# A change to a kernel

A Trainium2 kernel in raw Bass. Each change is traced through the code before it is run; then its result is given, and at the end why.

## The inputs

From the reference program:

~~~python
D_MODEL = 1024
BATCH = 1
SEQ = 1024
DEPTH = 1
N_META = 16
EPS = 1e-6
MLA_HEADS = 8
Q_LORA_RANK = 384
KV_LORA_RANK = 256
QK_NOPE_DIM = 128
QK_ROPE_DIM = 64
V_HEAD_DIM = 128
MLA_WIDTH = MLA_HEADS * V_HEAD_DIM
ROPE_THETA = 10000.0
Q_BLOCK = 128
HGRN_KEY_DIM = 128
HGRN_HEADS = D_MODEL // HGRN_KEY_DIM
HGRN_VAL_DIM = D_MODEL // HGRN_HEADS
HGRN_K_WIDTH = HGRN_HEADS * HGRN_KEY_DIM
HGRN_V_WIDTH = HGRN_HEADS * HGRN_VAL_DIM
CHUNK = 64
SUB_CHUNK = 16
N_SUB = CHUNK // SUB_CHUNK
HGRN_PAD = CHUNK - N_META
D_FF = -(-8 * D_MODEL // (3 * 256)) * 256
IN_SIZES = [Q_LORA_RANK, KV_LORA_RANK, QK_ROPE_DIM,
            HGRN_K_WIDTH, HGRN_K_WIDTH, HGRN_K_WIDTH, HGRN_V_WIDTH, HGRN_V_WIDTH,
            D_MODEL, D_MODEL]
IN_WIDTH = int(sum(IN_SIZES))
IN_SPLIT = [int(v) for v in np.cumsum(IN_SIZES)[:-1]]
kernel_name = "hybrid_mla_hgrn2_gated_encoder"
_drawn_inputs = setup_inputs
def setup_inputs(seed: int = 0) -> dict:
    key = jax.random.key(seed)
    ks = jax.random.split(key, 20)
    f32 = jnp.float32
    nrm = lambda k, shape, fan_in: jax.random.normal(k, shape, f32) * fan_in ** -0.5
    gain = lambda k, shape: 1.0 + 0.02 * jax.random.normal(k, shape, f32)
    return {
        "x": jax.random.normal(ks[0], (BATCH, SEQ, D_MODEL), f32),
        "meta_tokens": jax.random.normal(ks[1], (N_META, D_MODEL), f32),
        "g_mix_pre": gain(ks[2], (DEPTH, D_MODEL)),
        "w_in": nrm(ks[3], (DEPTH, D_MODEL, IN_WIDTH), D_MODEL),
        "g_cq": gain(ks[4], (DEPTH, Q_LORA_RANK)),
        "g_ckv": gain(ks[5], (DEPTH, KV_LORA_RANK)),
        "w_uq": nrm(ks[6], (DEPTH, Q_LORA_RANK, MLA_HEADS * (QK_NOPE_DIM + QK_ROPE_DIM)), Q_LORA_RANK),
        "w_ukv": nrm(ks[7], (DEPTH, KV_LORA_RANK, MLA_HEADS * (QK_NOPE_DIM + V_HEAD_DIM)), KV_LORA_RANK),
        "lb_logits": 0.1 * jax.random.normal(ks[8], (DEPTH + 1, 2, HGRN_K_WIDTH), f32),
        "g_hgrn": gain(ks[9], (DEPTH, HGRN_VAL_DIM)),
        "w_o": nrm(ks[10], (DEPTH, D_MODEL, D_MODEL), D_MODEL),
        "g_mix_post": gain(ks[11], (DEPTH, D_MODEL)),
        "g_ffn_pre": gain(ks[12], (DEPTH, D_MODEL)),
        "w_gate": nrm(ks[13], (DEPTH, D_MODEL, D_FF), D_MODEL),
        "w_up": nrm(ks[14], (DEPTH, D_MODEL, D_FF), D_MODEL),
        "w_down": nrm(ks[15], (DEPTH, D_FF, D_MODEL), D_FF),
        "g_ffn_post": gain(ks[16], (DEPTH, D_MODEL)),
    }
def setup_inputs(seed=0):
    import zlib
    import numpy as np
    out = dict(_drawn_inputs(seed))
    spreads = {}
    factors = {'meta_tokens': 2.798,
     'g_cq': 8.0,
     'g_ckv': 8.0,
     'lb_logits': 22.475,
     'g_hgrn': 25.128,
     'g_mix_post': 3.428,
     'g_ffn_pre': 3.474,
     'g_ffn_post': 17.473}
    for name, (base, spread) in spreads.items():
        noise = np.random.default_rng([zlib.crc32(name.encode()), seed]).standard_normal(out[name].shape)
        drawn = base * np.exp(spread * noise) if base else spread * noise
        out[name] = __import__('jax').numpy.asarray(drawn.astype(out[name].dtype))
    for name, factor in factors.items():
        out[name] = (out[name] * factor).astype(out[name].dtype)
    return out
~~~

## The kernel

This version passes the check below. Parts that the changes do not touch are left out, as marked.

~~~python
from contextlib import ExitStack
import numpy as np
import concourse.bass as bass
from concourse import mybir
F32 = mybir.dt.float32
F32R = mybir.dt.float32r
U32 = mybir.dt.uint32
ACT = mybir.ActivationFunctionType
ALU = mybir.AluOpType
AX = mybir.AxisListType
P = 128
D = 1024
SEQ = 1024
META = 16
L = SEQ + META
# ... lines 16 to 20 left out
HEADS = 8
# ... lines 22 to 30 left out
HALF = 512
GC = HALF // CH
TT = SEQ // P
# ... lines 34 to 46 left out
        self.sem, self.per = sem, per
    def wait(self, eng, at, k, lag=0):
        n = at.count(self.per, k, lag)
        if at.j is None and n <= 0:
            return
        assert at.j is not None or n > 0
        eng.wait_ge(self.sem, n)
# ... lines 54 to 76 left out
def normalize_and_values(nc, t, hn_hi, hn_lo, weights):
    with ExitStack() as c:
        def sb(name, shape, dt=F32):
            return c.enter_context(nc.sbuf_tensor(name, shape, dt))
# ... lines 81 to 87 left out
        stage = [t.values_h[:, 2 * i:2 * i + 2, :].rearrange("p a b -> p (a b)") for i in range(2)]
# ... lines 89 to 93 left out
        BANKS = 7
        bank = [c.enter_context(nc.psum_tensor(f"n_bank{i}", [P, HALF], F32)) for i in range(BANKS)]
        sum_bank = c.enter_context(nc.psum_tensor("n_sums", [P, HALF], F32))
        sem = t.sem
# ... lines 98 to 106 left out
        v_done, v_copied = sem("v_done"), sem("v_copied")
        v_out = t.v_out = [sem(f"v_out{i}") for i in range(2)]
# ... lines 109 to 120 left out
        with nc.Block() as block:
            @block.sync
            def _(sp):
# ... lines 124 to 142 left out
                for n, (part, tile) in enumerate(units):
                    rows = P if tile < TT else META
# ... lines 145 to 153 left out
            def _(act):
# ... lines 155 to 176 left out
                def evict(n):
                    part, tile = units[n]
                    rows = P if tile < TT else META
# ... lines 180 to 241 left out
            def _(dve):
# ... lines 243 to 247 left out
                def add(k):
# ... lines 249 to 305 left out
            def _(pe):
# ... lines 307 to 312 left out
                def token_sums():
                    pe.wait_ge(consts_in, 16)
                    pe.wait_ge(added, KT - 1)
                    for tile in range(UNITS):
                        rows = P if tile < TT else META
# ... lines 318 to 362 left out
        self.after = [sum(len(x) for x in chunks[:s + 1]) for s in range(6)]
# ... lines 364 to 393 left out
def hgrn_heads(nc, t, hn_hi, hn_lo, weights):
    with ExitStack() as c:
        def sb(name, shape, dt=F32):
            return c.enter_context(nc.sbuf_tensor(name, shape, dt))
# ... lines 398 to 408 left out
        values = t.values_h
# ... lines 410 to 413 left out
        waited = sb("waited", [P, 1])
        scan_mask = sb("scan_mask", [P, L], mybir.dt.uint8)
        bank = [c.enter_context(nc.psum_tensor(f"h_bank{i}", [P, HALF], F32)) for i in range(8)]
# ... lines 417 to 452 left out
        with nc.Block() as block:
# ... lines 454 to 582 left out
            def _(dve):
# ... lines 584 to 656 left out
                def states(h, i):
# ... lines 658 to 665 left out
                    for u in us:
# ... lines 667 to 672 left out
                        dve.scalar_tensor_tensor(out=state[dd][:, to, :], in0=state[dd][:, ch, :],
                                                 scalar=decay[dd][:, ch:ch + 1], in1=u_bank[:, u * P:(u + 1) * P],
                                                 op0=ALU.mult, op1=ALU.add).then_inc(state_done.sem, 1)
                        event += 1
                    assert event == STATE_AFTER[i]
                def keep(h, i):
# ... lines 679 to 693 left out
                    if dd == BWD:
                        kept.wait(dve, h, i + 1)
                        dve.tensor_tensor(scores[:], scores[:], diagonal[:], ALU.add).then_inc(scores_done.sem, 1)
# ... lines 697 to 727 left out
            def _(pe):
# ... lines 729 to 758 left out
                def inside(h, i):
# ... lines 760 to 769 left out
                    for span in (128, 64):
                        half = span // 2
# ... lines 772 to 800 left out
                def project(p, h, s):
                    made = projections(p)
                    w_lo_done.wait(pe, p, s + 1)
                    for i, (a, w) in enumerate(made.chunks[s]):
                        e = made.first(s) + i
                        same = [x for x in range(e) if made.banks[x] == made.banks[e]]
                        if same:
                            proj_copied.wait(pe, p, same[-1] + 1)
                        else:
                            last_use = max(x for x in range(N_PROJ) if OF_HEAD.banks[x] == made.banks[e])
                            proj_copied.wait(pe, p, last_use + 1, lag=1)
                        out = bank[made.banks[e]][:, 0:w]
                        for k in range(KT):
                            last = three(pe, out, w_hi[s % 2][:, k, :], w_lo[s % 2][:, k, :], hn_hi[:, k, a:a + w],
                                         hn_lo[:, k, a:a + w], k == 0, k == KT - 1)
                            if k == KT - 1:
                                last.then_inc(proj_done.sem, 1)
                            if h is not None:
                                for at, name, j in PE_STEPS:
                                    if at == e * KT + k:
                                        steps[name](h, j)
                steps = {"turn": turn, "updates": updates, "inside": inside, "outputs": outputs,
                         "norm_sum": norm_sum}
                def both(p, h):
                    if h is not None and h.j is None and h.base == 0:
                        pe.wait_ge(zeroed, 2)
                    for s in range(6):
                        project(p, h, s)
# ... lines 829 to 833 left out
LK = (TT + 1) * P
TAIL = HALF // 2
HEAD = L - TAIL
KEYS = [(0, 384), (384, HEAD - 384), (HEAD, TAIL)]
# ... lines 838 to 843 stand in the diff
            return memory.enter_context(t.nc.sbuf_tensor(name, shape, dt))
        def signal(name, per):
            return Signal(semaphores.enter_context(t.nc.semaphore(name)), per)
        self.mixed_first = sb("mixed_first", [P, KT, HALF])
        with ExitStack() as place:
            self.mixed_parts = {x: place.enter_context(t.nc.sbuf_tensor(f"mixed_first_{x}", [P, KT, HALF], F32R))
                                for x in ("hi", "lo")}
        self.parts = {(n, x): sb(f"{n}_{x}", [P, k, w], F32R)
# ... lines 852 to 865 stand in the diff
        aw_raw, aw_hi, aw_lo, aw_in, aw_hi_done, aw_lo_done = lat.weights
        TILES = [("ckv", 0), ("ckv", 1), ("cq", 0), ("cq", 1), ("cq", 2)]
        width = {"ckv": L, "cq": SEQ, "kr": L}
        chunks = {"ckv": CHUNKS3, "cq": CHUNKS2}
        raw = {x: t.raw[:, s * L:s * L + width[x[0]]] for s, x in enumerate(LATENTS)}
        square = {x: sb(f"l_square_{x[0]}{x[1]}", [P, width[x[0]]]) for x in TILES}
        rs = {n: sb(f"rs_{n}", [P, width[n]]) for n in ("ckv", "cq")}
        hi, lo = ({n: lat.parts[n, x] for n in ("ckv", "cq")} for x in ("hi", "lo"))
        turned = sb("kr_turned", [P, L])
        bank = [c.enter_context(nc.psum_tensor(f"l_bank{i}", [P, HALF], F32)) for i in range(8)]
        sum_banks = {"cq": bank[3:5], "ckv": bank[5:8]}
        sem = t.sem
# ... lines 878 to 884 left out
        v_done, v_copied = sem("mv_done"), sem("mv_copied")
        v_out = lat.values_out
        units = [(half, tile) for half in range(2) for tile in range(TT + 1)]
        BY_DVE = [("ckv", 1), ("cq", 2)]
        with nc.Block() as block:
            @block.sync
            def _(sp):
                sp.dma_start(w_raw[0][:], t.d["w_v"][0]).then_inc(w_in[0], 16)
                sp.dma_start(lat.table[:], t.d["rope"]).then_inc(table_in, 16)
                sp.dma_start(w_raw[1][:], t.d["w_v"][1]).then_inc(w_in[1], 16)
                sp.dma_start(aw_raw[:], t.d["w_head"][0]).then_inc(aw_in.sem, 16)
                for n, (half, tile) in enumerate(units):
# ... lines 897 to 903 stand in the diff
                    pool.memset(part[:, :, L:].bitcast(F32), 0.0).then_inc(padded, 1)
                for b in range(2):
# ... lines 906 to 912 left out
            def _(act):
                def weight_hi(b):
                    act.wait_ge(w_in[b], 16)
                    act.copy(w_hi[b][:], w_raw[b][:]).then_inc(w_hi_done, 1)
                def rms(n, tiles):
                    act.wait_ge(summed[n], 1)
                    for i, (a, w) in enumerate(chunks[n]):
# ... lines 920 to 925 left out
                    act.activation(hi[n][:, i, 0:width[n]], raw[n, i], ACT.Copy,
                                   scale=t.gain(n, i)).then_inc(hi_done[n], 1)
# ... lines 928 to 936 stand in the diff
                    if x == ("ckv", 0):
                        act.preload_act_table_set("natural_log_exp_and_others")
# ... lines 939 to 943 left out
                for u in range(len(units)):
# ... lines 945 to 949 left out
                    if u == 6:
                        for x, (a, w) in enumerate(KEYS):
                            act.wait_ge(folded, x + 1)
                            act.copy(lat.kr[:, key_at(a, w)], bank[x][:, 0:w]).then_inc(hi_done["kr"], 1)
                    if u == 8:
                        act.wait_ge(aw_in.sem, 16)
                        act.copy(aw_hi[:], aw_raw[:]).then_inc(aw_hi_done.sem, 1)
            @block.vector
            def _(dve):
# ... lines 959 to 961 left out
                dve.tensor_tensor(turned[:], raw["kr", 0], lat.table[:], ALU.mult).then_inc(turned_done, 1)
# ... lines 963 to 972 left out
                for x, (a, w) in enumerate(KEYS):
                    dve.wait_ge(hi_done["kr"], x + 1)
                    low = slice(P - ROPE, P)
                    dve.tensor_tensor(lat.kr[low, key_at(a, w)], bank[x][low, 0:w],
                                      lat.kr[low, key_at(a, w)].bitcast(F32), ALU.subtract).then_inc(lo_done["kr"], 1)
            @block.tensor
            def _(pe):
# ... lines 980 to 993 left out
                for u, (half, tile) in enumerate(units):
                    if tile == 0:
                        pe.wait_ge(w_lo_done, half + 1)
                    if u >= 3:
                        pe.wait_ge(v_copied, u - 2)
# ... lines 999 to 1003 left out
def attention_heads(nc, t, weights, lat, used):
    with ExitStack() as c:
        def sb(name, shape, dt=F32):
            return c.enter_context(nc.sbuf_tensor(name, shape, dt))
        rec = [sb(f"rec{i}", [P, HALF]) for i in range(2)]
        mixed_second = sb("mixed_second", [P, HALF])
# ... lines 1010 to 1019 left out
        TILES, QS = TT + 1, HALF // P
# ... lines 1021 to 1033 left out
        s_bank = [c.enter_context(nc.psum_tensor(f"a_scores{i}", [P, 2 * HALF], F32)) for i in range(2)]
        bank = [c.enter_context(nc.psum_tensor(f"a_bank{i}", [P, HALF], F32)) for i in range(4)]
        tail_bank, turn_bank, o_bank = bank[0], bank[1:3], bank[3]
        first, second = s_bank[0][:, 0:HALF], s_bank[0][:, HALF:2 * HALF]
        PIECES = [("k", 2 * QT, KVT, ckv, a, w, out) for (a, w), out in zip(KEYS, (first, second, tail_bank[:]))]
# ... lines 1039 to 1041 left out
        NP_ = len(PIECES)
        OF_SEGMENT = (range(5), range(5, 7))
        BY_ACT = [i for i, piece in enumerate(PIECES) if not piece[0].startswith("rope")]
# ... lines 1045 to 1048 left out
        piece_done, piece_hi, piece_read = (signal("a_piece", NP_), signal("a_piece_hi", len(BY_ACT)),
                                            signal("a_read", NP_))
        fold_done, fold_hi, fold_lo = signal("fold_done", 2), signal("fold_hi", 2), signal("fold_lo", 2)
        head_done, s_done = signal("s_head_done", 2 * QS), signal("s_done", 2 * QS)
# ... lines 1053 to 1058 left out
        mixed_out = signal("mixed_out", 16)
        first_hi, first_lo = t.sem("mixed_first_hi"), t.sem("mixed_first_lo")
        def iterations(eng, both):
            both(At(0), None)
            both(At(1), At(0))
            with eng.Fori(0, HEADS // 2 - 1) as j:
                both(At(2, j, 2), At(1, j, 2))
                both(At(3, j, 2), At(2, j, 2))
            both(None, At(HEADS - 1))
# ... lines 1068 to 1071 left out
        with nc.Block() as block:
            @block.sync
            def _(sp):
                for s in used:
                    sp.sem_clear(s)
                def both(p, h):
                    if p is not None:
                        v_hi_done.wait(sp, p, 1, lag=1)
# ... lines 1080 to 1087 stand in the diff
                                     t.d_mv[0:META, TT, bass.ts(hp, P)]).then_inc(v_in.sem, 16)
                    if h is not None:
                        hh = h.index()
                        for i in range(2):
                            mix_done.wait(sp, h, i + 1, lag=1)
                            cols = slice(i * HALF, (i + 1) * HALF)
                            sp.dma_start(gate[i][:], dram_head(t.d_ga, hh)[:, cols]).then_inc(gate_in[i].sem, 16)
                            sp.dma_start(rec[i][:], dram_head(t.d_r, hh)[:, cols]).then_inc(gate_in[i].sem, 16)
                    if p is not None:
# ... lines 1097 to 1103 stand in the diff
            @block.gpsimd
            def _(pool):
                pool.memset(minus_scale[:], -SM_SCALE).then_inc(cleared, 1)
                pool.wait_ge(cleared, 1)
                pool.memset(v_raw[:, TT, :], 0.0).then_inc(cleared, 1)
                pool.wait_ge(cleared, 2)
                for half in range(2):
                    pool.memset(q_rope["lo", half][ROPE:P, :].bitcast(F32), 0.0).then_inc(cleared, 1)
                pool.wait_ge(cleared, 4)
                def weights(at, k):
                    w_hi_done.wait(pool, at, k)
                    pool.tensor_tensor(w_lo[:], w_raw[:], w_hi[:].bitcast(F32), ALU.subtract
                                       ).then_inc(w_lo_done.sem, 1)
                def values(p):
                    par = p.base % 2
                    v_hi_done.wait(pool, p, 1)
                    pool.tensor_tensor(v["lo", par][:], v_raw, v["hi", par][:].bitcast(F32), ALU.subtract
                                       ).then_inc(v_lo_done.sem, 1)
                def both(p, h):
                    for which, (cur, nxt) in enumerate(segments(p, h)):
                        if p is not None:
                            if which == 0:
# ... lines 1126 to 1132 stand in the diff
                            pool.tensor_tensor(mixed(x, i), mixed(x, i), rec[i][:].unsqueeze(1), ALU.add
                                               ).then_inc(mix_done.sem, 1)
                iterations(pool, both)
            @block.scalar
            def _(act):
                def weights(at, k):
                    w_in.wait(act, at, 16 * k)
                    piece_done.wait(act, at, NP_ * (k - 1))
                    act.copy(w_hi[:], w_raw[:]).then_inc(w_hi_done.sem, 1)
                def piece(p, i):
                    name, _, _, _, a, w, src = PIECES[i]
                    if name == "k":
                        par = p.base % 2
                        piece_done.wait(act, p, i + 1)
                        s_done.wait(act, p, 0, lag=1)
                        act.copy(k_nope["hi", par][:, key_at(a, w)], src[:, 0:w]).then_inc(piece_hi.sem, 1)
                        return
                    half = int(name[-1])
                    s_done.wait(act, p, (half + 1) * QS, lag=1)
                    piece_done.wait(act, p, i + 1)
                    act.copy(q_nope["hi", half][:], src).then_inc(piece_hi.sem, 1)
                def fold_high(p, half):
                    fold_done.wait(act, p, half + 1)
                    act.copy(q_rope["hi", half][:], o_bank[:]).then_inc(fold_hi.sem, 1)
                def values(p):
                    par = p.base % 2
                    v_in.wait(act, p, 32)
                    pv_done.wait(act, p, 0, lag=1)
                    act.copy(v["hi", par][:], v_raw).then_inc(v_hi_done.sem, 1)
                def softmax(nxt, j):
                    x, i = nxt
                    e = i * QS + j
                    shift_done.wait(act, x, e + 1)
                    turn_done.wait(act, x, (i + 1) * TILES, lag=1)
                    act.activation(prob[i][:, j, 0:HEAD], s_bank[j % 2][:, 0:HEAD], ACT.Exp,
                                   bias=shift[i][:, j:j + 1], scale=SM_SCALE, accum_out=sums[i][:, j:j + 1])
                    act.activation(prob[i][:, j, HEAD:L], tail_bank[:, j % 2 * TAIL:(j % 2 + 1) * TAIL], ACT.Exp,
                                   bias=shift[i][:, j:j + 1], scale=SM_SCALE,
                                   accum_out=sums_tail[i][:, j:j + 1]).then_inc(exp_done.sem, 1)
                def high(cur, k):
# ... lines 1173 to 1176 left out
                    act.copy(turned_hi[k % RING][:], turn_bank[k % 2][:]).then_inc(p_hi.sem, 1)
                act.preload_act_table_set("natural_log_exp_and_others")
                def split_high(k):
                    if k == 0:
                        piece_done.wait(act, At(HEADS - 1), NP_)
                    mix_done.wait(act, At(k), 1)
                    act.copy(lat.mixed_parts["hi"][:, k, :], lat.mixed_first[:, k, :]).then_inc(first_hi, 1)
                def segment(cur, nxt, p, which):
                    last = p is None
                    if p is not None:
                        for i in OF_SEGMENT[which]:
                            if i in BY_ACT:
                                piece(p, i)
# ... lines 1190 to 1192 left out
                    if p is not None:
                        fold_high(p, which)
                    for j in range(QS):
# ... lines 1196 to 1199 left out
                        if nxt is not None:
                            softmax(nxt, j)
                        if j == 1 and p is not None:
                            if which == 0:
                                values(p)
                            else:
# ... lines 1206 to 1212 stand in the diff
            @block.vector
            def _(dve):
                def piece(p, i):
                    name, _, _, _, a, w, src = PIECES[i]
                    if i in BY_ACT:
                        piece_hi.wait(dve, p, BY_ACT.index(i) + 1)
                    if name == "k":
                        par = p.base % 2
                        dve.tensor_tensor(k_nope["lo", par][:, key_at(a, w)], src[:, 0:w],
                                          k_nope["hi", par][:, key_at(a, w)].bitcast(F32),
                                          ALU.subtract).then_inc(piece_read.sem, 1)
                        return
                    half = int(name[-1])
                    if name.startswith("nope"):
                        dve.tensor_tensor(q_nope["lo", half][:], src, q_nope["hi", half][:].bitcast(F32),
                                          ALU.subtract).then_inc(piece_read.sem, 1)
                    else:
                        piece_done.wait(dve, p, i + 1)
                        fold_done.wait(dve, p, half)
                        dve.tensor_tensor(q_turned[:], src, table[:, a:a + w],
                                          ALU.mult).then_inc(piece_read.sem, 1)
                def fold_low(p, half):
                    fold_hi.wait(dve, p, half + 1)
                    dve.tensor_tensor(q_rope["lo", half][0:ROPE, :], o_bank[0:ROPE, :],
                                      q_rope["hi", half][0:ROPE, :].bitcast(F32), ALU.subtract
                                      ).then_inc(fold_lo.sem, 1)
                def find_top(nxt, j):
                    x, i = nxt
                    e = i * QS + j
                    head_done.wait(dve, x, e + 1)
                    dve.tensor_reduce(top[i][:, j:j + 1], s_bank[j % 2][:, 0:HEAD], AX.X, ALU.max
                                      ).then_inc(top_done.sem, 1)
                def find_shift(nxt, j):
                    x, i = nxt
                    e = i * QS + j
                    col = slice(j, j + 1)
                    s_done.wait(dve, x, e + 1)
                    dve.tensor_reduce(top_tail[i][:, col], tail_bank[:, j % 2 * TAIL:(j % 2 + 1) * TAIL], AX.X, ALU.max
                                      ).then_inc(top_done.sem, 1)
                    top_done.wait(dve, x, 2 * e + 2)
                    dve.scalar_tensor_tensor(out=shift[i][:, col], in0=top[i][:, col], scalar=top_tail[i][:, col],
                                             in1=minus_scale[:], op0=ALU.max, op1=ALU.mult
                                             ).then_inc(shift_done.sem, 1)
                def normalize(nxt, j):
                    x, i = nxt
                    e = i * QS + j
                    col = slice(j, j + 1)
                    exp_done.wait(dve, x, e + 1)
                    dve.tensor_tensor(inv[i][:, col], sums[i][:, col], sums_tail[i][:, col], ALU.add
                                      ).then_inc(sum_done.sem, 1)
                    sum_done.wait(dve, x, e + 1)
                    dve.reciprocal(inv[i][:, col], inv[i][:, col]).then_inc(inv_done.sem, 1)
                    inv_done.wait(dve, x, e + 1)
                    dve.tensor_scalar(prob[i][:, j, :], prob[i][:, j, :], inv[i][:, col], None, ALU.mult
                                      ).then_inc(p_done.sem, 1)
# ... lines 1268 to 1273 left out
                def split_low(k):
                    dve.wait_ge(first_hi, k + 1)
                    dve.tensor_tensor(lat.mixed_parts["lo"][:, k, :], lat.mixed_first[:, k, :],
                                      lat.mixed_parts["hi"][:, k, :].bitcast(F32), ALU.subtract).then_inc(first_lo, 1)
                def segment(cur, nxt, p, which):
# ... lines 1279 to 1287 left out
                    for j in range(QS):
# ... lines 1289 to 1292 left out
                        if nxt is not None:
                            find_shift(nxt, j)
                        if cur is not None and 2 * j + 3 < TILES:
                            low(cur, 2 * j + 3)
                        if nxt is not None and j:
                            normalize(nxt, j - 1)
                        if nxt is not None and j == QS - 1:
                            normalize(nxt, j)
                        if last:
                            split_low(which * QS + j)
                    if cur is not None:
                        h, i = cur
                        pv_done.wait(dve, h, (i + 1) * TILES)
                        gate_in[i].wait(dve, h, 32)
                        if i:
                            mixed_out.wait(dve, h, 16, lag=1)
# ... lines 1309 to 1315 stand in the diff
            @block.tensor
            def _(pe):
                def project(p, i):
                    _, first_w, n, of, a, w, out = PIECES[i]
                    if i == 0:
                        w_lo_done.wait(pe, p, 1)
                        exp_done.wait(pe, p, QS - 1, lag=1)
                    elif i == 2:
                        exp_done.wait(pe, p, QS, lag=1)
                    elif i == 3:
                        piece_read.wait(pe, p, 1)
                    elif i == 4:
# ... lines 1328 to 1333 stand in the diff
                                     of["hi"][:, k, a:a + w], of["lo"][:, k, a:a + w], k == 0, k == n - 1)
                    last.then_inc(piece_done.sem, 1)
                def fold(p, half, cur):
                    piece_read.wait(pe, p, 5 + 2 * half)
                    fold_lo.wait(pe, p, half)
                    if cur is not None:
                        h, i = cur
                        gated.wait(pe, h, i)
                    pe.matmul(o_bank[:], t.const("fold"), q_turned[:], start=True, stop=True
                              ).then_inc(fold_done.sem, 1)
                def nope_terms(nxt, j, out, a, w):
                    x, i = nxt
                    par = x.base % 2
                    qs = slice(j * P, (j + 1) * P)
                    for n, (q, k) in enumerate((("hi", "hi"), ("hi", "lo"), ("lo", "hi"))):
                        pe.matmul(out, q_nope[q, i][:, qs], k_nope[k, par][:, key_at(a, w)], start=(n == 0), stop=False)
                def rope_terms(nxt, j, out, a, w):
                    x, i = nxt
# ... lines 1352 to 1365 stand in the diff
                        fold_lo.wait(pe, x, i + 1)
                    for part in parts:
                        last = rope_terms(nxt, j, *part)
                    last.then_inc(head_done.sem, 1)
                def score_tail(nxt, j):
                    x, i = nxt
                    exp_done.wait(pe, x, i * QS + j)
                    part = (tail_bank[:, j % 2 * TAIL:(j % 2 + 1) * TAIL], HEAD, TAIL)
                    nope_terms(nxt, j, *part)
                    rope_terms(nxt, j, *part).then_inc(s_done.sem, 1)
                def turn(cur, k):
                    h, i = cur
                    p_lo.wait(pe, h, i * TILES + k - 1)
                    a = k * P if k < TT else LAST
                    for j in range(QS):
                        if k == 0:
                            p_done.wait(pe, h, i * QS + j + 1)
# ... lines 1383 to 1397 left out
                def segment(cur, nxt, p, which):
# ... lines 1399 to 1404 left out
                    if p is not None:
                        fold(p, which, cur)
                    for j in range(QS):
                        if nxt is not None:
                            score_head(nxt, j, p)
# ... lines 1410 to 1412 left out
                        if nxt is not None:
                            score_tail(nxt, j)
                        if cur is not None:
                            if 2 * j + 3 < TILES:
                                turn(cur, 2 * j + 3)
# ... lines 1418 to 1429 stand in the diff
        def shared(*tensors):
            with ExitStack() as place:
                return [place.enter_context(nc.sbuf_tensor(n, shape, dt)) for n, shape, dt in tensors]
# ... lines 1433 to 1439 left out
        w_raw, w_hi, w_lo = weights.blocks()
        over_hi, over_lo = (x[:].rearrange("p (j n) -> p j n", j=4) for x in (weights.over_hi, weights.over_lo))
# ... lines 1442 to 1458 left out
        bank = [c.enter_context(nc.psum_tensor(f"f_bank{i}", [P, HALF], F32)) for i in range(8)]
# ... lines 1460 to 1502 left out
        y_bank, sum_bank, rs_bank = bank[6:8], bank[0], bank[1]
        sem = t.sem
        w_in = [sem(f"fw_in{i}") for i in range(2)]
        w_hi_done, w_lo_done, w_used = sem("fw_hi_done"), sem("fw_lo_done"), sem("fw_used")
        OUT_BLOCKS = 2 * KT
        TILES = 2 * DIRECT
# ... lines 1509 to 1514 stand in the diff
        o_scaled, h_done, h_squared, h_added, h_summed, h_rs = (
            sem(n) for n in ("out_scaled", "h_done", "h_squared", "h_added", "h_summed", "h_rs"))
# ... lines 1517 to 1534 left out
        result_banks, in_bank = bank[2:6], sem("result_in_bank")
        LAST_OF_BLOCK = (KT - 1, 2 * KT - 1, FT - 1)
        GROUPS = [range(4 * g, min(4 * g + 4, FT)) for g in range(6)]
        def add_last(eng, by, m):
            eng.wait_ge(f_scaled, KT + m + 1)
            eng.wait_ge(h2_in[1], 32)
            eng.tensor_tensor(y[1][:, m, :], y[1][:, m, :], h2[1][m], ALU.add).then_inc(last_added[by], 1)
# ... lines 1542 to 1555 left out
        with nc.Block() as block:
            @block.sync
            def _(sp):
# ... lines 1559 to 1584 left out
                def store_pair(pair, i):
                    f, half = ((0, 0), (1, 1), (0, 1), (1, 0))[i]
                    sp.wait_ge(pair_prod, at_pair(pair, i) + 1)
                    sp.dma_start(t.d_hidden[half, :, DIRECT + 2 * pair + f, :], hid[i % 2]).then_inc(hid_out[i % 2], 16)
# ... lines 1589 to 1609 left out
                def store(s, m, n):
# ... lines 1611 to 1614 left out
                    else:
                        sp.wait_ge(out_added, m + n)
# ... lines 1617 to 1622 stand in the diff
                    sp.dma_start(mixed_raw[:, i * MP_:(i + 1) * MP_, :], src).then_inc(m_in[i], 16)
                    load(i + 3)
                for b in range(5, OUT_BLOCKS):
# ... lines 1626 to 1630 left out
                    elif b in (12, 13):
# ... lines 1632 to 1690 left out
            def _(pool):
                def add_square(e):
# ... lines 1693 to 1700 left out
                    pool.tensor_tensor(y_sum[:], square[(e - 1) % 2] if m == 1 else y_sum[:], square[e % 2],
                                       ALU.add).then_inc(o_added, 1)
# ... lines 1703 to 1722 left out
            def _(act):
                def weight_hi(b):
# ... lines 1725 to 1731 left out
                    act.copy(w_hi[b % 2][:], w_raw[b % 2][:]).then_inc(w_hi_done, 1)
                def inverse_rms_of(dst, src, summed_, used, done, s):
                    act.wait_ge(summed_, s + 1)
                    if s:
                        act.wait_ge(used, KT)
# ... lines 1737 to 1743 left out
                def mixed_hi(k):
                    act.wait_ge(m_in[k // MP_], 16)
                    act.copy(in_second["hi"][:, k, :], mixed_raw[:, k, :]).then_inc(m_hi, 1)
                def projected(b):
                    s, m = b // KT, b % KT
                    act.wait_ge(o_done, b + 1)
                    act.copy(h[s][:, m, :], bank[b % 2][:]).then_inc(o_copied, 1)
# ... lines 1751 to 1753 left out
                    act.activation(square[b % 2], bank[b % 2][:], ACT.Square).then_inc(o_squared, 1)
# ... lines 1755 to 1761 left out
                def normed_hi(s, m):
                    act.wait_ge(n_done, KT * s + m + 1)
                    act.copy(ffn_in[s]["hi"][:, m, :], n[s][:, m, :]).then_inc(n_hi, 1)
# ... lines 1765 to 1768 left out
                def t_hi(count, i):
# ... lines 1770 to 1772 left out
                    act.copy(t_parts["hi"][:, i], t_raw[i]).then_inc(t_hi_done, 1)
                def product_hi(mat, i):
# ... lines 1775 to 1781 left out
                    act.copy(set_hi[:, i], product_source(mat, i)).then_inc(set_hi_done, 1)
                def copy_first(mat):
# ... lines 1784 to 1786 left out
                    act.copy(p1[:], bank_of(mat, 0)[:]).then_inc(p1_copied, 1)
# ... lines 1788 to 1956 left out
            def _(dve):
# ... lines 1958 to 1961 left out
                def residual(s, m):
# ... lines 1963 to 1966 left out
                    dve.tensor_tensor(h[s][:, m, :], h[s][:, m, :], x_res[:, m, :], ALU.add).then_inc(h_done, 1)
                def add_square(e, src):
# ... lines 1969 to 1971 left out
                    dve.tensor_tensor(h_sum[:], h_sum[:], src, ALU.add).then_inc(h_added, 1)
                def normalize(s, m):
                    dve.scalar_tensor_tensor(out=n[s][:, m, :], in0=h[s][:, m, :], scalar=t.gain("ffn_pre", m),
                                             in1=rs2[:], op0=ALU.mult, op1=ALU.mult).then_inc(n_done, 1)
# ... lines 1976 to 2005 left out
                def combine(mat):
# ... lines 2007 to 2011 left out
                    dve.tensor_tensor(s1, a21, a22, ALU.add).then_inc(combined, 1)
# ... lines 2013 to 2034 left out
                def add_result(e):
# ... lines 2036 to 2038 left out
                    dve.tensor_tensor(sq_sum[:], sq_sum[:], y_square[e % 2][:], ALU.add).then_inc(y_added, 1)
# ... lines 2040 to 2045 left out
                    dve.scalar_tensor_tensor(out=y[s][:, m, :], in0=y[s][:, m, :], scalar=t.gain("ffn_post", m),
                                             in1=rs_bank[:], op0=ALU.mult, op1=ALU.mult).then_inc(f_scaled, 1)
                def finish(m):
# ... lines 2049 to 2054 stand in the diff
                    weight_lo_out(b)
                    if b in (3, 4):
                        for k in range(MP_):
# ... lines 2058 to 2223 left out
            def _(pe):
                def project(b, between=(None, None)):
                    s = b // KT
                    if b:
                        pe.wait_ge(w_lo_done, b)
                    if b >= 2:
                        pe.wait_ge(o_squared, b - 1)
                    for k in range(KT):
                        if b == KT:
                            pe.wait_ge(m_lo, k + 1)
                        last = three(pe, bank[b % 2][:], w_hi[b % 2][:, k, :], w_lo[b % 2][:, k, :],
                                     mixed[s]["hi"][:, k, :], mixed[s]["lo"][:, k, :], k == 0, k == KT - 1)
                        if k == between[0]:
                            between[1]()
                    last.then_inc(o_done, 1)
# ... lines 2239 to 2342 left out
class Shared:
    def __init__(self, nc, ctx):
        self.nc, self.sems, self.taken = nc, ctx, []
    def sem(self, name):
        handle = self.sems.enter_context(self.nc.semaphore(name))
        self.taken.append(handle)
        return handle
# ... lines 2350 to 2364 left out
def constants():
    s, q = np.arange(P)[:, None], np.arange(P)[None, :]
    parts = [np.ones((P, P)), s == q, s % 64 == q % 64, s <= q, s > q]
# ... lines 2368 to 2374 left out
def bass_hybrid_encoder_layer(nc, d, out):
    with ExitStack() as ctx:
# ... lines 2377 to 2379 left out
        t.d_v = nc.dram_tensor("values", (P, TT + 1, D), F32, kind="Internal").ap()
        t.d_mv = nc.dram_tensor("attention_values", (P, TT + 1, D), F32, kind="Internal").ap()
        t.d_mixed = nc.dram_tensor("mixed", (HEADS, P, HALF), F32, kind="Internal").ap()
# ... lines 2383 to 2386 left out
        t.d_r = nc.dram_tensor("hgrn_out", (HEADS, P, SEQ), F32, kind="Internal").ap()
        t.consts = ctx.enter_context(nc.sbuf_tensor("consts", [P, N_CONSTS], F32))
        t.gains = ctx.enter_context(nc.sbuf_tensor("gains", [P, N_GAINS], F32))
        t.lb = ctx.enter_context(nc.sbuf_tensor("lb", [P, 2 * HEADS], F32))
        t.omlb = ctx.enter_context(nc.sbuf_tensor("one_minus_lb", [P, 2 * HEADS], F32))
        t.momlb = ctx.enter_context(nc.sbuf_tensor("minus_one_minus_lb", [P, 2 * HEADS], F32))
        ctx.enter_context(nc.sbuf_tensor("to_row", [P, 40], F32))
        weights = Weights(nc, t, lambda name, shape, dt: ctx.enter_context(nc.sbuf_tensor(name, shape, dt)))
        with nc.sbuf_tensor("raw", [P, RAW], F32) as raw:
            t.raw = raw
            with nc.sbuf_tensor("hn_hi", [P, KT, LP], F32R) as hi, nc.sbuf_tensor("hn_lo", [P, KT, LP], F32R) as lo, \
                    nc.sbuf_tensor("values_h", [P, TT + 1, P], F32) as t.values_h:
                hn_hi, hn_lo = hi[:, :, 0:L], lo[:, :, 0:L]
                normalize_and_values(nc, t, hn_hi, hn_lo, weights)
                hgrn_heads(nc, t, hn_hi, hn_lo, weights)
            with ExitStack() as of_attention:
# ... lines 2403 to 2411 stand in the diff
    return np.asarray(w).reshape(n, P, m).transpose(1, 0, 2)
def lay_out(x, meta_tokens, g_mix_pre, w_in, g_cq, g_ckv, w_uq, w_ukv, lb_logits, g_hgrn, w_o, g_mix_post,
# ... lines 2414 to 2425 left out
    a["w_hgrn"] = np.stack([block(n, h) for h in range(HEADS) for n in IN_HGRN]
# ... lines 2427 to 2447 left out
        np.full((P, 1), EPS, np.float32)], axis=1)
# ... lines 2449 to 2461 left out
~~~

## The check

Each version is built for the chip and then run in the instruction-level simulator with its race detector on. The run must end, and the outputs must be finite and agree with the reference within bounds. A version can fail by a data race, a semaphore race, a deadlock, NaN or inf, wrong values, a read of memory that it has not written, or a refusal by the build. The simulator fills memory that was never written with NaN and refuses most reads of bytes that still belong to an earlier tile.

## Change 1, to the kernel above

~~~diff
--- before.py
+++ after.py
@@ -838,6 +838,7 @@
 def key_at(a, w):
     a += LP - L if a >= HEAD else 0
     return slice(a, a + w)
+STAGES = 3
 class Latents:
     def __init__(self, t, weights, memory, semaphores):
         def sb(name, shape, dt=F32):
@@ -852,14 +853,14 @@
                       for n, k, w in (("cq", QT, SEQ), ("ckv", KVT, LK)) for x in ("hi", "lo")}
         self.kr = sb("kr_pair", [P, LP], F32R)
         self.table = sb("rope_table", [P, LP])[:, 0:L]
-        self.values_out = [semaphores.enter_context(t.nc.semaphore(f"mv_out{i}")) for i in range(2)]
+        self.values_out = [semaphores.enter_context(t.nc.semaphore(f"mv_out{i}")) for i in range(STAGES)]
         self.weights = (*(x[0] for x in weights.blocks()),
                         signal("aw_in", 16), signal("aw_hi_done", 1), signal("aw_lo_done", 1))
 def latents(nc, t, lat):
     with ExitStack() as c:
         def sb(name, shape, dt=F32):
             return c.enter_context(nc.sbuf_tensor(name, shape, dt))
-        stage = [sb(f"mv_stage{i}", [P, HALF]) for i in range(2)]
+        stage = [sb(f"mv_stage{i}", [P, HALF]) for i in range(STAGES)]
         w_raw = [sb(f"lw_raw{i}", [P, KVT, HALF]) for i in range(2)]
         w_hi = [sb(f"lw_hi{i}", [P, KVT, HALF], F32R) for i in range(2)]
         w_lo = [sb(f"lw_lo{i}", [P, KVT, HALF], F32R) for i in range(2)]
@@ -897,7 +898,7 @@
                     rows = P if tile < TT else META
                     sp.wait_ge(v_copied, n + 1)
                     sp.dma_start(t.d_mv[0:rows, tile, half * HALF:(half + 1) * HALF],
-                                 stage[n % 2][0:rows, :]).then_inc(v_out[n % 2], 16)
+                                 stage[n % STAGES][0:rows, :]).then_inc(v_out[n % STAGES], 16)
             @block.gpsimd
             def _(pool):
                 for part in (hi["ckv"], lo["ckv"]):
@@ -928,9 +929,9 @@
                 def value_copy(u):
                     rows = P if units[u][1] < TT else META
                     act.wait_ge(v_done, u + 1)
-                    if u >= 2:
-                        act.wait_ge(v_out[u % 2], 16 * (u // 2))
-                    act.copy(stage[u % 2][0:rows, :], bank[5 + u % 3][0:rows, :]).then_inc(v_copied, 1)
+                    if u >= STAGES:
+                        act.wait_ge(v_out[u % STAGES], 16 * (u // STAGES))
+                    act.copy(stage[u % STAGES][0:rows, :], bank[5 + u % 3][0:rows, :]).then_inc(v_copied, 1)
                 for x in TILES:
                     if x not in BY_DVE:
                         act.activation(square[x][:], raw[x], ACT.Square).then_inc(squared[x], 1)
@@ -1080,8 +1081,8 @@
                         v_lo_done.wait(sp, p, 1, lag=1)
                         if p.j is None and p.base == 0:
                             sp.wait_ge(cleared, 4)
-                            for out in lat.values_out:
-                                sp.wait_ge(out, 16 * (TT + 1))
+                            for n, out in enumerate(lat.values_out):
+                                sp.wait_ge(out, 16 * len(range(n, 2 * (TT + 1), STAGES)))
                         hp = p.index()
                         sp.dma_start(v_raw[:, 0:TT, :], t.d_mv[:, 0:TT, bass.ts(hp, P)]).then_inc(v_in.sem, 16)
                         sp.dma_start(v_raw[META_AT:P, TT, :],
@@ -1097,7 +1098,7 @@
                         w_hi_done.wait(sp, p, 1)
                         w_lo_done.wait(sp, p, 1)
                         sp.dma_start(w_raw[:], dram_block(t.d["w_head"], p.index() + 1)).then_inc(w_in.sem, 16)
-                    if h is not None:
+                    if p is not None and h is not None:
                         mix_done.wait(sp, h, 2)
                         sp.dma_start(dram_head(t.d_mixed, hh), mixed_second[:]).then_inc(mixed_out.sem, 16)
                 iterations(sp, both)
@@ -1126,7 +1127,7 @@
                                 values(p)
                             else:
                                 weights(p, 2)
-                        if cur is not None:
+                        if cur is not None and (p is not None or cur[1] == 0):
                             x, i = cur
                             gated.wait(pool, x, i + 1)
                             gate_in[i].wait(pool, x, 32)
@@ -1206,7 +1207,19 @@
                                 weights(p, 2)
                         if last:
                             split_high(which * QS + j)
+                def begin(p):
+                    for i in BY_ACT:
+                        piece(p, i)
+                    values(p)
+                    for half in range(2):
+                        fold_high(p, half)
+                    weights(p, 2)
+                    for j in range(QS):
+                        softmax((p, 0), j)
                 def both(p, h):
+                    if h is None:
+                        begin(p)
+                        return
                     for which, (cur, nxt) in enumerate(segments(p, h)):
                         segment(cur, nxt, p, which)
                 iterations(act, both)
@@ -1309,7 +1322,22 @@
                         dve.tensor_tensor(mixed(h, i), o_bank[:].unsqueeze(1), gate[i][:].unsqueeze(1), ALU.mult
                                           ).then_inc(gated.sem, 1)
                 dve.wait_ge(cleared, 4)
+                def begin(p):
+                    for i in range(NP_ - 1):
+                        piece(p, i)
+                    fold_low(p, 0)
+                    piece(p, NP_ - 1)
+                    fold_low(p, 1)
+                    for j in range(QS):
+                        find_top((p, 0), j)
+                        find_shift((p, 0), j)
+                        if j:
+                            normalize((p, 0), j - 1)
+                    normalize((p, 0), QS - 1)
                 def both(p, h):
+                    if h is None:
+                        begin(p)
+                        return
                     for which, (cur, nxt) in enumerate(segments(p, h)):
                         segment(cur, nxt, p, which)
                 iterations(dve, both)
@@ -1328,6 +1356,8 @@
                         piece_read.wait(pe, p, 2)
                     elif i == 5:
                         exp_done.wait(pe, p, 2 * QS - 1, lag=1)
+                        piece_read.wait(pe, p, 4)
+                    elif i == 6:
                         piece_read.wait(pe, p, 5)
                     for k in range(n):
                         last = three(pe, out[:, 0:w], w_hi[:, first_w + k, :], w_lo[:, first_w + k, :],
@@ -1352,14 +1382,17 @@
                     qs = slice(j * P, (j + 1) * P)
                     pe.matmul(out, q_rope["hi", i][:, qs], kr[:, key_at(a, w)], start=False, stop=False)
                     return pe.matmul(out, q_rope["lo", i][:, qs], kr[:, key_at(a, w)], start=False, stop=True)
+                def parts_of(j):
+                    return ((s_bank[j % 2][:, 0:HALF], 0, HALF), (s_bank[j % 2][:, HALF:HEAD], HALF, HEAD - HALF))
                 def score_head(nxt, j, p):
                     x, i = nxt
                     exp_done.wait(pe, x, i * QS + j - 1)
                     if j == 0:
-                        piece_read.wait(pe, x, 4 + 2 * i)
                         if p is not None:
                             piece_read.wait(pe, p, 7 if i == 0 else 5)
-                    parts = ((s_bank[j % 2][:, 0:HALF], 0, HALF), (s_bank[j % 2][:, HALF:HEAD], HALF, HEAD - HALF))
+                        else:
+                            piece_read.wait(pe, x, 4 + 2 * i)
+                    parts = parts_of(j)
                     for part in parts:
                         nope_terms(nxt, j, *part)
                     if j == 0:
@@ -1418,12 +1451,32 @@
                             multiply(cur, 2 * j + 1)
                     if cur is not None:
                         multiply(cur, TILES - 1)
+                def begin(p):
+                    for i in range(NP_ - 1):
+                        project(p, i)
+                    fold(p, 0, None)
+                    project(p, NP_ - 1)
+                    first_part, second_part = parts_of(0)
+                    piece_read.wait(pe, p, NP_ - 1)
+                    nope_terms((p, 0), 0, *first_part)
+                    fold(p, 1, None)
+                    nope_terms((p, 0), 0, *second_part)
+                    for part in (first_part, second_part):
+                        last = rope_terms((p, 0), 0, *part)
+                    last.then_inc(head_done.sem, 1)
+                    score_tail((p, 0), 0)
+                    for j in range(1, QS):
+                        score_head((p, 0), j, p)
+                        score_tail((p, 0), j)
                 def both(p, h):
+                    if h is None:
+                        begin(p)
+                        return
                     for which, (cur, nxt) in enumerate(segments(p, h)):
                         segment(cur, nxt, p, which)
                 iterations(pe, both)
-    return mixed_out.sem
-def output_and_ffn(nc, t, weights, mixed_first, mixed_out):
+    return mixed_out.sem, mixed_second, rec[1]
+def output_and_ffn(nc, t, weights, mixed_first, mixed_out, last_mixed, last_rec):
     with ExitStack() as c:
         def sb(name, shape, dt=F32):
             return c.enter_context(nc.sbuf_tensor(name, shape, dt))
@@ -1509,6 +1562,7 @@
         DOWN = OUT_BLOCKS + 2 * TILES
         BLOCKS = DOWN + 6 * KT
         m_in = [sem(f"m_in{i}") for i in range(2)]
+        last_mix_done = sem("last_mix_done")
         x_in, m_hi, m_lo = sem("xres_in"), sem("m_hi"), sem("m_lo")
         o_done, o_copied, o_squared, o_added, o_summed, o_rs = (
             sem(f"out_{n}") for n in ("done", "copied", "squared", "added", "summed", "rs"))
@@ -1617,6 +1671,8 @@
                     sp.dma_start(t.out[:, m:m + n, s * HALF:(s + 1) * HALF], y[s][:, m:m + n, :]).then_inc(stored, 16)
                 load(1)
                 load(2)
+                sp.wait_ge(last_mix_done, 1)
+                sp.dma_start(t.d_mixed[HEADS - 1], last_mixed[:]).then_inc(mixed_out, 16)
                 sp.wait_ge(mixed_out, 16 * HEADS)
                 for i in range(2):
                     src = t.d_mixed[i * MP_:(i + 1) * MP_].rearrange("k p n -> p k n")
@@ -2049,6 +2105,7 @@
                     scale(0, m)
                     dve.wait_ge(f_scaled, m + 1)
                     dve.tensor_tensor(y[0][:, m, :], y[0][:, m, :], h2[0][m], ALU.add).then_inc(out_added, 1)
+                dve.tensor_tensor(last_mixed[:], last_mixed[:], last_rec[:], ALU.add).then_inc(last_mix_done, 1)
                 weight_lo_out(1)
                 clear_h_sum(0)
                 for b in range(2, KT + 2):
@@ -2403,9 +2460,9 @@
                 lat = Latents(t, weights, of_attention, ctx)
                 latents(nc, t, lat)
                 used, t.sems = list(t.taken), ctx
-                mixed_out = attention_heads(nc, t, weights, lat, used)
+                of_mixed = attention_heads(nc, t, weights, lat, used)
         early.close()
-        output_and_ffn(nc, t, weights, lat.mixed_parts, mixed_out)
+        output_and_ffn(nc, t, weights, lat.mixed_parts, *of_mixed)
 def columns(v, n):
     return np.asarray(v).reshape(n, P).T
 def moving_last(w, n, m):
~~~

### Trace

1. The diff, hunk by hunk.
- `STAGES = 3`; `values_out` has 3 semaphores and `mv_stage` 3 buffers (2 KiB more per partition). Store, wait and copy indices use `% STAGES`.
- The attention sync engine waits on each store semaphore by its own count.
- The sync engine's store of `mixed_second` and the pool's add for half 1 are skipped when `p is None`.
- ACT, DVE and PE get `begin(p)` for the first call.
- In `project`, piece 5 waits for read 4 and piece 6 for read 5.
- `score_head` takes one `piece_read` wait in place of two; `parts_of` is factored out.
- `attention_heads` returns `mixed_second` and `rec[1]`. In the last phase DVE adds them, increments `last_mix_done`, and sync stores head 7.

2. Do the stage counts hold? There are 18 units. Units 0, 1, 2 do not wait. Unit 3 waits for `v_out[0]` at 16, which is the store of unit 0. Unit 9 waits for `v_out[0]` at 48, the stores of 0, 3 and 6. Unit 17 waits for `v_out[2]` at 80, the stores of 2, 5, 8, 11 and 14. Each store into a slot is issued only after the copy that itself waited for the previous store, so two DMAs never fill one count together. The final wait is 16 * len(range(n, 18, 3)) = 96 for each n, and 6 stores each give 96. The partial tiles, units 8 and 17, write and read 16 rows only. PSUM banks 5 to 7 keep their three-way rotation and `v_copied` wait.

3. Space: growth is 2 KiB in a phase whose full total cannot be formed from the printed lines. Growth is small and the sum is skipped.

4. `begin` on PE, projections. Pieces 0, 1, 2 go to `first`, `second` and the tail bank. Piece 3 waits for read 1 and piece 4 for read 2, which fits `first` and `second` again. Piece 5 waits for read 4 (piece 3 drained) and piece 6 for read 5 (piece 4 drained). The lines that give destinations for pieces 3 to 6 are left out; the waits fit an alternation between the two banks. `first` and `second` are different 2 KiB banks of `s_bank[0]`, so PE writing one while DVE reads the other is no collision under the Trainium skill's PSUM page (bank and quadrant decide). In steady state `exp_done` at 2*QS-1 with lag 1 still frees `s_bank[0]` before piece 5.

5. Can `begin` deadlock? PE: pieces 0 to 5, fold 0, piece 6, wait for read 6, nope terms, fold 1. DVE: pieces 0 to 5, `fold_low(0)`, piece 6, `fold_low(1)`. ACT: pieces 0, 1, 2, 3, 5, values, folds 0 and 1, weights, softmax. Fold 0 needs read 5, given by DVE piece 4. `fold_low(0)` needs `fold_hi` 1, which ACT gives after `values`, needing only the two V DMAs. Piece 6 on DVE needs `piece_done` 7 and `fold_done` 1; PE supplies both with no need of `fold_lo`. Fold 1 needs read 7 and `fold_lo` 1, both then available. ACT `weights(p, 2)` needs `piece_done` 7 and the head 1 weight DMA, whose issue waits for the first high and low weights, behind sync's earlier waits. Pool's `values` and `weights` have producers in the same order. No cycle appears.

6. The first nope terms write columns 0:512 of `s_bank[0]`, the bank of piece 5. `piece_read.wait(pe, p, NP_ - 1)` is 6, so DVE has finished piece 5, and ACT's read precedes it through `piece_hi`. The second part writes the bank of piece 6, and fold 1 has waited for read 7. The rope terms need `q_rope` half 0: fold 1 waits for `fold_lo` 1, which follows `fold_hi` 1, and DVE began after `cleared` reached 4. `o_bank` is overwritten by fold 1 under the same wait.

7. The score loop. Tail 0 waits for nothing, and the tail bank was drained at read 3. Head 1 uses `s_bank[1]`. Tail 1 waits for `exp_done` 1, so DVE and ACT are off the tail bank. Head 2 waits for 1, tail 2 for 2, head 3 for 2, tail 3 for 3. DVE alternates top, shift and the previous normalization; `normalize(j-1)` needs exp j, produced by ACT from shift j, already done. Four exps, tops and normalizations equal one ordinary half. ACT's `turn_done` wait with lag 1 is negative for head 0 and returns.

8. Does `score_head` lose a wait? With nxt = (p, 0) it waits for 7 reads of p, above 4. With nxt = (h, 1) and p the next head it waits for 5 reads of p, which is beyond all 7 of h. With p None it keeps 4 + 2 = 6. The removed wait was implied each time.

9. The last head. `mixed_out` gets 7 stores from attention, and DVE's lagged wait for head 7 needs 112, met by those. `mix_done` ends at 15, and `split_high(7)` needs 15. The lagged sync waits concern earlier heads. The new phase adds the eighth store, and sync waits for 128. `last_mix_done` is incremented by DVE before `weight_lo_out(1)`, with no wait in front of it. `load(1)` and `load(2)` precede the wait on sync, so no cycle is seen.

10. Are the operands complete? DVE waited for `gate_in[1]` at 32 for this head, so the `rec[1]` load has landed. DVE wrote `mixed_second` in the earlier Block. A same-engine write then read needs an ordering by the Trainium skill's VectorE page, and the two accesses lie in separate Blocks, with the rest of a phase boundary between. Shapes are [P, 512] float32 throughout, legal for DVE in SBUF. `d_mixed[7]` is [P, 512].

11. Who owns those bytes now? Both tensors belong to the closed attention stack. A last-phase buffer over them, written before the add or before the store finishes, would break them; ACT can write `h[0]` and `square` with no order to the add. The two tensors and `rec[0]` are the first attention allocations, roughly 67 KiB above the start of `Latents`. The last phase's allocations are left out, so no overlap can be shown. `mixed_parts` is already read by handle past its scope in this way. `mixed_raw` is loaded only after `mixed_out` reaches 128, so it is safe even if placed there.

12. Weighing: counts, bank reuse and the new opening close on printed waits. The riskiest access is the add on `last_mixed` and `last_rec` after their scope; `gate_in[i].wait(dve, h, 32)` and the `last_mix_done` wait close its producers and reader, while its placement rests on unprinted allocations. The forecast is a pass, with a data race by overlap as the main alternative.

Verdict before the run: it passes the check (chance of passing: 70 in 100).

### Result

The version passed the check. It also gave the right result on a Trainium2 chip.

## Why change 1 passed

A near version failed with a data race:

~~~text
RaceCondition: Single-core race (core 0)
WRITE(q_nope_hi0) without proper synchronization with prior op READ(mv_stage3) that updates mv_out3 to 64, but this WRITE only waited on mv_out3 >= 48. The prior op is SDMA packets on HWDGE queue of SP (qSPDynamicHW) engines 0,1,2,3,4,5,6,7,8,9,10,11,12,13,14,15 (#165 on engine 0).
Prior Instruction I-4773 :  SP DMACopy wait:S[mv_copied]>=16 out=[dt.float32@attention_values_set+6656:[[9216, 128], [1, 512]]] in=[dt.float32@mv_stage3_set:[[512, 128], [1, 512]]] queue=qSPDynamicHW mode=Copy oob_is_err=True cce_op=AluOpType.bypass single_packet=False ant_dge_precooked=True  update:S[mv_out3]+=16
[cut]
~~~

From that version to this one:

~~~diff
--- before.py
+++ after.py
@@ -839,5 +839,5 @@
     a += LP - L if a >= HEAD else 0
     return slice(a, a + w)
-STAGES = 4
+STAGES = 3
 class Latents:
     def __init__(self, t, weights, memory, semaphores):
@@ -1389,7 +1389,8 @@
                     exp_done.wait(pe, x, i * QS + j - 1)
                     if j == 0:
-                        piece_read.wait(pe, x, 4 + 2 * i)
                         if p is not None:
                             piece_read.wait(pe, p, 7 if i == 0 else 5)
+                        else:
+                            piece_read.wait(pe, x, 4 + 2 * i)
                     parts = parts_of(j)
                     for part in parts:
~~~

The weak place is the end of `latents`: each staging buffer's last store is awaited by no later copy. With `STAGES = 3`, units 15, 16 and 17 wait for 80, while every `mv_out` ends at 96. The only printed wait for those last stores is `sp.wait_ge(out, ...)` in attention, on the sync engine.

What lies over the buffers decides. By the printed allocation order, `mv_stage0` to `mv_stage2` likely share addresses with the first three attention tensors, `rec[0]`, `rec[1]` and `mixed_second`, all `[P, HALF]`. The `rec` loads are issued by sync after those waits. DVE writes `mixed_second` only after `gate_in[i].wait(dve, h, 32)`, which those loads feed.

With four stages, `mv_stage3` reached `q_nope_hi0`, as the message names. Unit 15 is its last user (units 3, 7, 11, 15). ACT had waited for 16 * (15 // 4) = 48, and the store raises it to 64. ACT writes `q_nope["hi", 0]` in `piece`, before `values` waits on `v_in`, so sync's wait does not order it. The rule, from the code and the message: a compute engine's next write of those bytes must be ordered behind a sync DMA's read of the buffer, by the writer's own wait or through a chain of waits like the one over `gate_in`. Other placements were not run.

The trace in hindsight. The forecast was right. The pass rests in part on two steps of the trace: step 2 recounted correctly (80 at unit 17, 96 at the end for each semaphore), and steps 5 to 8 closed the new opening. But step 2 stopped at sync's wait and never asked which attention tensor takes over the `mv_stage` bytes, or whether its writer waits for the last store. That is the near version's fault. Step 4 guessed the destinations of pieces 3 to 6 from left-out lines. Step 11 left the last phase's overlap open, also on left-out lines; the simulator and chip runs found no such fault, so that doubt is settled for this placement.

To carry over. When a change adds staging buffers whose last DMA is awaited by only one engine in the next phase, work out which next-phase tensors lie over each buffer, and check that each first writer is ordered behind that wait.
